# A change to a kernel

A Trainium2 kernel in raw Bass. Each change is traced through the code before it is run; then its result is given, and at the end why.

## The inputs

From the reference program:

~~~python
D_MODEL = 1024
BATCH = 1
SEQ = 256
DEPTH = 2
N_A_LAYERS = DEPTH // 2
N_B_LAYERS = DEPTH - N_A_LAYERS
D_FF = 2816
CHUNK = 128
GMLP_HALF = 2 * D_MODEL
GMLP_GROUPS = 16
GMLP_GROUP_DIM = GMLP_HALF // GMLP_GROUPS
N_HEADS = 8
QK_NOPE = 128
QK_ROPE = 64
V_DIM = 128
KV_RANK = 256
Q_RANK = 512
Q_BLOCK = 128
ROPE_THETA = 10000.0
RMS_EPS = 1e-6
LN_EPS = 1e-5
NEG_INF = -1e30
DEPTH_2 = 1
HEAD_DIM = 64
N_HEADS_FOX = 8
N_HEADS_DSA = 8
N_IDX_HEADS = 8
IDX_DIM = 64
TOPK_MAX = 256
N_BUCKETS = 32
MAX_DISTANCE = 128
EPS = 1e-6
NEG_INF_2 = -1e30
FOX_W = N_HEADS_FOX * HEAD_DIM
DSA_W = N_HEADS_DSA * HEAD_DIM
IDX_Q_W = N_IDX_HEADS * IDX_DIM
IN_SPLITS = (FOX_W, FOX_W, FOX_W, N_HEADS_FOX,
             DSA_W, HEAD_DIM, HEAD_DIM,
             IDX_Q_W, IDX_DIM, N_IDX_HEADS,
             D_MODEL, D_MODEL)
IN_WIDTH = 3 * FOX_W + N_HEADS_FOX + DSA_W + 2 * HEAD_DIM + IDX_Q_W + IDX_DIM + N_IDX_HEADS + 2 * D_MODEL
_drawn_inputs = setup_inputs
def setup_inputs(seed=0):
    out = dict(first_inputs(seed))
    for name, value in second_inputs(seed + 1).items():
        if name != "x":
            out[name + "_2"] = value
    return out
def setup_inputs(seed=0):
    import zlib
    import numpy as np
    out = dict(_drawn_inputs(seed))
    spreads = {}
    factors = {'ffn_post_g': 3.542,
     'mix_pre_g': 2.792,
     'gmlp_ln_g': 6.138,
     'gmlp_ln_b': 6.276,
     'gmlp_b_s': 4.107,
     'kv_norm_g': 4.412,
     'kv_a_norm_g': 4.65,
     'mla_q_norm_g': 8.0,
     'ffn1_norm_2': 8.0,
     'mix_norm_2': 6.732,
     'b_forget_2': 8.0,
     'fox_q_norm_2': 8.0,
     'fox_k_norm_2': 8.0,
     'dsa_q_norm_2': 8.0,
     'dsa_k_norm_2': 8.0,
     'ffn2_norm_2': 22.195,
     'rel_bias_2': 5.154}
    for name, (base, spread) in spreads.items():
        noise = np.random.default_rng([zlib.crc32(name.encode()), seed]).standard_normal(out[name].shape)
        drawn = base * np.exp(spread * noise) if base else spread * noise
        out[name] = __import__('jax').numpy.asarray(drawn.astype(out[name].dtype))
    for name, factor in factors.items():
        out[name] = (out[name] * factor).astype(out[name].dtype)
    return out
~~~

## The kernel

This version passes the check below. Parts that the changes do not touch are left out, as marked.

~~~python
import math
from contextlib import ExitStack
import numpy as np
import concourse.bass as bass
import concourse.mybir as mybir
F32 = mybir.dt.float32
F32R = mybir.dt.float32r
I32 = mybir.dt.int32
ALU = mybir.AluOpType
ACT = mybir.ActivationFunctionType
AX = mybir.AxisListType
P = 128
NB = 2
TOK = NB * P
D = 1024
KT = D // P
BANK = 512
UNIT = 1024
RAW = 5
SPLIT = 10
# ... lines 21 to 28 left out
    def __init__(self, nc, ctx, name, by=1):
        self.sem = ctx.enter_context(nc.semaphore(name))
        self.by, self.n, self.at, self.known = by, 0, {}, False
    def mark(self, *events):
        self.n += self.by
        for event in events:
            self.at[event] = self.n
        return self.by
    def after(self, event):
        return self.at[event] if self.known else self.at.get(event, 1)
# ... lines 39 to 45 left out
        self.n, self.at = [0] * n, {}
    def take(self, event, place=None):
        place = sum(self.n) % len(self.n) if place is None else place
        self.at[event] = place, self.n[place]
# ... lines 50 to 52 left out
    def sem(self, event):
        return self.sems[self.place(event)]
    def former(self, event):
        return self.at.get(event, (0, 0))[1]
    def emptied(self, event):
        return self.former(event) + 1
# ... lines 59 to 61 left out
    def then_inc(self, sem, by):
        return self
    def wait_ge(self, sem, value):
        return self
# ... lines 66 to 113 left out
    def __init__(self, name, source, arrival, chain, lag=None, order=None):
        self.name, self.source, self.arrival, self.chain, self.lag = name, source, arrival, chain, lag
        self.order = order
        self.emptied_by = lambda b: [c for c in chain(b) if isinstance(c, tuple) and c[0] in EMPTIES][0]
        self.units, self.pieces = [], []
    def add(self, units, cols, source=None, arrival=None):
# ... lines 120 to 128 left out
        self.cue = cue
class Chain:
    def __init__(self, b, items, ready, low):
        self.b, self.items, self.ready, self.low, self.part, self.side = b, items, ready, low, 0, 0.0
class Plan:
    def __init__(self):
        self.steps, self.active, self.fillers = [], [], []
        self.clock, self.done = dict.fromkeys(("PE", "ACT", "DVE", "POOL", "DMA"), 0.0), {}
        self.units, self.gain, self.n_hi, self.n_split, self.n_begun, self.n_used, self.over = [], [], 0, 0, 0, 0, set()
# ... lines 138 to 140 left out
    def weights(self, w, ranges, gain=None):
        return self.beside([(w, a, b) for a, b in ranges], gain)
    def beside(self, columns, gain=None):
        width = sum(b - a for _, a, b in columns)
# ... lines 145 to 155 left out
        return self.units[j][0][0].shape[1], sum(w for _, w in self.units[j])
# ... lines 157 to 164 left out
        cue = self.holders[place]
# ... lines 166 to 189 left out
        if cue[0] in TURNS and n == TURNS[cue[0]] % len(parts):
# ... lines 191 to 193 left out
    def emit(self, cue, ready=0.0):
        for n in range(len(self.parts(cue))):
            ready = self.emit_part(cue, n, ready)
        self.done[cue] = ready
    def seen(self, *cue):
        return Seen(cue)
    def chain(self, b, *items, low=False, after=None):
        self.active.append(Chain(b, list(items), self.clock["PE"] if after is None else after, low))
# ... lines 202 to 270 left out
        for _ in range(4):
# ... lines 272 to 312 left out
        self.run([(g, b, i) for b, i in order])
    def run(self, order):
        for g, b, i in order:
            n = len(g.units)
            if g.units[i] == min(g.last_unit(p[4]) for p in g.pieces[-1] + g.pieces[0]):
                self.finish(b)
            if i == 0:
                while not self.pair_free():
                    self.pass_time()
                self.take_pair((*g.name, b), g.emptied_by(b))
            self.wait_for(*{arrival(b, kt)[0] for kt, _, _, _, _, _, arrival in g.pieces[i]})
            self.step((g, b, i))
            self.need(g.units[i])
            us = sum(matmuls(width, 3) for _, _, _, width, _, _, _ in g.pieces[i])
            self.clock["PE"] = max(self.clock["PE"], self.split_done[g.units[i]]) + us
            if b == 1:
                self.used([(g.units[i], None)])
            if i == n - 1:
                self.chain(b, *g.chain(b))
            if self.split_ahead() < 3:
                self.pump()
            self.turn()
            self.pump()
# ... lines 336 to 342 left out
def constants():
# ... lines 344 to 355 left out
    return {"c_packed": packed, "c_inv_freq": np.tile(inv_freq, (P, 1)), "c_onehot": onehot}
def gain_plan(d):
    at, plan = 0, []
# ... lines 359 to 370 left out
def build(nc, d, out):
    ctx = ExitStack()
    with ctx:
# ... lines 374 to 376 left out
        w_raw = sb("w_raw", [P, RAW, UNIT])
        w_hi = sb("w_hi", [P, SPLIT, UNIT], F32R)
        w_lo = sb("w_lo", [P, SPLIT, UNIT], F32R)
        h = sb("h", [P, NB, D])
        work = sb("work", [P, NB, D])
        nT = (sb("nT_hi", [P, KT, TOK], F32R), sb("nT_lo", [P, KT, TOK], F32R))
        post_g = sb("post_g", [P, D])
        second_g = sb("second_g", [P, 2, BANK])
        cst = sb("cst", [P, 6 * P])
# ... lines 386 to 389 left out
        gcol = sb("gcol", [P, n_rows])
        row_of = {name: r for name, r, _ in gains}
        rope = sb("rope", [P, NB, 2, 32])
        ident, flip, mask = cst[:, 0:P], cst[:, P:2 * P], cst[:, 2 * P:4 * P]
        upto, ones = cst[:, 4 * P:5 * P], cst[:, 5 * P:6 * P]
        bias_dram = nc.dram_tensor("bias_rows", [8, 384], F32, kind="Internal").ap()
# ... lines 396 to 407 left out
        hT, th = {}, {}
# ... lines 409 to 469 left out
        def bank(i, a=0, n=BANK):
            return ps[:, i * BANK + a:i * BANK + a + n]
# ... lines 472 to 475 left out
        def r_half(b):
            return stat[:, b, 5:6]
        def signal(name, by=1):
            return Signal(nc, ctx, name, by)
        pairs = Banks(nc, ctx, "pair", 3)
        tbank = Banks(nc, ctx, "tbank", 2)
# ... lines 482 to 487 stand in the diff
        bias_out, bias_in, hg_in = signal("bias_store", 16), signal("bias_load", 16), signal("hg_load", 16)
        out_done = [signal(f"out_store{b}", 16) for b in range(NB)]
        unit_used, turned_out, product = signal("pe_unit"), signal("pe_transposed"), signal("pe_product")
        hi_made, tanh_made, hi_out = signal("w_hi"), signal("act_tanh"), signal("act_hi_out")
# ... lines 492 to 502 stand in the diff
            def arrival(b, kt):
                event = ("nT", stage, b, kt // 4)
                return event, tbank.sem(event), tbank.emptied(event)
            return arrival
        def out_of(ring, *name):
            def arrival(b, kt):
# ... lines 509 to 511 left out
        def nT_items(stage, b):
            return [("nT", stage, b, 0), ("nT", stage, b, 1), ("measure", stage, b)]
        def add_chain(name, post, stage):
            def items(b):
                first = [("post", name, b), ("h_add", name, b)] if post else [("plain_add", name, b)]
                return first + (nT_items(stage, b) if stage else [])
# ... lines 518 to 527 left out
        def ffn_groups(f, planned, post, stage_next, before=None):
            slices, down = planned
            for s, (n, units) in enumerate(slices):
                def items(b, s=s):
                    return [("silu", f, s, b), ("hT", f, s, b)]
                g = Group(("silu", f, s), nT, n_arrival("kv" if before else f"f{f}"), items, 5 if s else None if f else 2)
                g.n = n
                g.add(units, [(0, n, "G"), (n, n, "U")])
                groups["silu", f, s] = g
                if s == 0 and before:
# ... lines 538 to 543 stand in the diff
                    plan.emit(("post_load", f"f{f}"))
                if s == 2 and f == 0:
                    plan.emit(("ws_load",))
                    plan.chain(2, plan.seen("ws_load"), *[("ws_turn", q) for q in range(4)], low=True)
            g = Group(("down", f), hT[f], out_of(tbank, "hT", f), add_chain(f"f{f}", post is not None, stage_next), 7)
            groups["down", f] = g.add(down, [(0, BANK, "D0"), (BANK, BANK, "D1")])
# ... lines 550 to 552 left out
        w_gmlp = [plan.weights(d["gmlp_w_in"][0], [(c, c + D)], R["mix_pre_g"]) for c in (2048, 3072, 0, 1024)]
        w_gmlp_out = plan.weights(d["gmlp_w_out"][0], [(0, D)])
        f_w.append(ffn_plan(1, d["ffn_w_gate"][0, 1], d["ffn_w_up"][0, 1], d["ffn_w_down"][0, 1]))
        w_dkv = plan.weights(d["w_dkv"], [(0, 320)], R["kv_norm_g"])
# ... lines 557 to 564 left out
        w_in, mix_gain = d["w_in_2"], R["mix_norm_2"]
# ... lines 566 to 569 left out
        for c, name in ((GA, "w_branch_a_2"), (GB, "w_branch_b_2")):
            w_gate.append(plan.weights(w_in, [(c, c + D)], mix_gain))
            w_branch.append(plan.weights(d[name], [(0, D)]))
        w_out = plan.weights(d["w_out_2"], [(0, D)])
        f_w.append(ffn_plan(5, d["ffn2_w_gate_2"], d["ffn2_w_up_2"], d["ffn2_w_down_2"]))
        def att_items(stage, b, g, slot):
# ... lines 576 to 586 stand in the diff
                first = [("gelu", "V", s0, b)]
                return first + ([("ln_stats", b)] if s0 == 2 else [])
            return items
        def gu_items(s0):
            def items(b):
                free = [plan.seen("yT", 1, b)] if s0 == 2 else []
                return [plan.seen("ln_affine", s0 + 1, b), *free, ("gelu", "U", s0, b), ("mix", b, s0), ("mix_u", b, s0),
                        ("yT", s0, b), ("yT", s0 + 1, b)]
            return items
        for s0 in (0, 2):
            if s0 == 2:
                items = []
                for s in range(4):
                    for b in range(NB):
# ... lines 601 to 623 left out
        def fill(units, cue, last=False):
# ... lines 625 to 647 left out
        for half_, units in enumerate(w_uq):
# ... lines 649 to 698 left out
        for name, units in w_heads:
# ... lines 700 to 731 left out
        def halves(q):
            return slice(q * BANK, (q + 1) * BANK)
# ... lines 734 to 745 left out
        def att_place(stage, b, slot):
            at = 3 * BANK * (slot // 2) + BANK * b
# ... lines 748 to 757 left out
        def pe_program(e):
# ... lines 759 to 771 left out
            def product3(dst, x, w, start, stop):
                e.matmul(dst, x[0], w[0], start=start, stop=False, skip_group_check=True)
                e.matmul(dst, x[0], w[1], start=False, stop=False, skip_group_check=True)
                return e.matmul(dst, x[1], w[0], start=False, stop=stop, skip_group_check=True)
            waited = {}
            def unit(g, b, i):
                j, event = g.units[i], (*g.name, b)
                if i == 0:
# ... lines 780 to 792 stand in the diff
                    ins = product3(dst, (x[0][:, kt, cols(b)], x[1][:, kt, cols(b)]),
                                   (whi[:, a, c:c + width], wlo[:, a, c:c + width]), starts, stops)
# ... lines 795 to 801 stand in the diff
                event = ("gain_cols", r0)
                tbank.take(event)
                i = 6 + tbank.place(event)
                if tbank.former(event):
                    e.wait_ge(tbank.sem(event), tbank.former(event))
# ... lines 807 to 812 stand in the diff
                transpose(("nT", stage, b, q), [h[:, b, (4 * q + c) * P:(4 * q + c + 1) * P] for c in range(4)])
            def bias_rows():
                event = ("bias_rows",)
                tbank.take(event)
                i = 6 + tbank.place(event)
                e.wait_ge(pos_in.sem, pos_in.all())
                if tbank.former(event):
                    e.wait_ge(tbank.sem(event), tbank.former(event))
                e.matmul(bank(i, 0, 384)[0:8, :], relb[:, :], onehot[:, :], start=True, stop=True,
                         skip_group_check=True).then_inc(product.sem, product.mark(event))
            def hT_turn(f, s, b):
                n = groups["silu", f, s].n
                e.wait_ge(pairs.sem(("silu", f, s, b)), pairs.emptied(("silu", f, s, b)))
                transpose(("hT", f, s, b), [th[f][:, b, c:c + P] for c in range(0, n, P)])
            def ws_turn(q):
                e.wait_ge(ws_in.sem, ws_in.after("ws"))
                transpose(("ws", q), [wsT[:, 4 * q + k, :] for k in range(4)])
            def mix(b, s0):
                if b == 0 and s0 == 0:
                    e.wait_ge(tbank.sem(("ws", 3)), tbank.emptied(("ws", 3)))
                e.wait_ge(ln_made.sem, ln_made.after((s0 + 1, b)))
# ... lines 834 to 839 left out
            def yT_turn(s, b):
                if s % 2 == 0:
                    e.wait_ge(dve_out.sem, dve_out.after(("y", s, b)))
# ... lines 843 to 845 left out
            def cT_turn(b):
                e.wait_ge(dve_out.sem, dve_out.after(("kr", b)))
                transpose(("cT", b), [kv_nat[:, b, 0:128], kv_nat[:, b, 128:256], kv_nat[:, b, 256:384]])
            def kT_part(half_, pair):
                units = w_ukv[half_]
                w = [parts(j) for j, _ in units]
                if pair == 0:
                    e.wait_ge(lo_made.sem, lo_made.after(units[-1][0]))
# ... lines 854 to 856 left out
                dst = take_pair(("kT", half_, pair))[0]
# ... lines 858 to 863 left out
            def v_part(half_, b):
                units = w_ukv[half_]
                w = [parts(j) for j, _ in units]
                dst = take_pair(("v", half_, b))[0].rearrange("p (h c) -> p h c", h=4)
# ... lines 868 to 872 left out
            def qlT_turn(b):
                e.wait_ge(dve_out.sem, dve_out.after(("ql", b)))
                transpose(("qlT", b), [q_nat[:, b, k * P:(k + 1) * P] for k in range(4)])
            def qr_part(half_, b):
                units = w_uq[half_]
                w = [parts(j) for j, _ in units]
                if b == 0:
                    e.wait_ge(lo_made.sem, lo_made.after(units[-1][0]))
                if half_ == 0:
                    e.wait_ge(tbank.sem(("qlT", b)), tbank.emptied(("qlT", b)))
                dst = take_pair(("qr", half_, b))[0][:, 0:256].rearrange("p (h c) -> p h c", h=4)
# ... lines 884 to 887 left out
            def qn_part(half_, pair):
                units = w_uq[half_]
                w = [parts(j) for j, _ in units]
                dst = take_pair(("qn", half_, pair))[0]
# ... lines 892 to 901 left out
            def att_scores(stage, b, g, slot):
# ... lines 903 to 922 left out
                for c in range(2):
                    two = [s[:, score_slot(2 * c + r), :] for r in range(2)]
                    for r in range(2):
# ... lines 926 to 928 left out
                        elif stage == "fox":
                            e.matmul(two[r], fqT[rr, 2 * g + c, cols(b)], fkT[rr, 2 * g + c, 0:nk], start=True, stop=False,
                                     skip_group_check=True)
                        else:
                            e.matmul(two[r], dqT[rr, 2 * g + c, cols(b)], dkT[rr, 0:nk], start=True, stop=False,
                                     skip_group_check=True)
                    for r in range(2):
                        h_, rr = 4 * g + 2 * c + r, slice(64 * r, 64 * r + 64)
                        if stage == "mla":
                            ins = e.matmul(two[r], qrT[rr, 2 * g + c, cols(b)], krT[rr, 0:nk], start=False, stop=True,
                                           skip_group_check=True)
# ... lines 940 to 942 left out
                        else:
                            at = (2 * c + r + 1) * TOK
                            ins = e.matmul(two[r], flip, (bias1, bias2)[g][:, at - nk:at], start=False, stop=True,
                                           skip_group_check=True)
                ins.then_inc(product.sem, product.mark(event))
            def att_turn(stage, b, g, slot):
                p = att_p(stage, b, slot)
                e.wait_ge(dve_out.sem, dve_out.after(("p", stage, b, g)))
                for kb in range(b + 1):
                    transpose(("pT", stage, b, g, kb), [p[:, k, kb * P:(kb + 1) * P] for k in range(4)])
            def att_values(stage, b, g, slot):
# ... lines 954 to 962 left out
                dst = take_pair(event)[0]
# ... lines 964 to 977 left out
            def ikT_turn(b):
                e.wait_ge(dve_out.sem, dve_out.after(("dk", b)))
                transpose(("ikT", b), [small[:, b, 0:128], small[:, b, 128:256]])
            def index(b, q):
# ... lines 982 to 987 left out
                for k in range(4):
                    rr = slice(64 * (k % 2), 64 * (k % 2) + 64)
                    ins = e.matmul(s[:, score_slot(k), :], dqT[rr, 2 * q + k // 2, cols(b)], ikT[rr, 0:nk], start=True, stop=True,
                                   skip_group_check=True)
                ins.then_inc(product.sem, product.mark(event))
            def cum_part(b):
                e.wait_ge(dve_out.sem, dve_out.after(("lf", b)))
                i = take_pair(("cum", b))[0][:, 0:8]
                ins = e.matmul(i, upto, lf[:, b, :], start=True, stop=b == 0, skip_group_check=True)
                if b == 1:
                    ins = e.matmul(i, ones, lf[:, 0, :], start=False, stop=True, skip_group_check=True)
# ... lines 999 to 1002 left out
            def head_turn(name, b):
                e.wait_ge(dve_out.sem, dve_out.after((name, b)))
                transpose((name, b), [nat[:, b, k * P:(k + 1) * P] for k in range(4)])
            def mT_turn(s, b):
                e.wait_ge(dve_out.sem, dve_out.after(("merged", s, b)))
                transpose(("mT", s, b), [gate_b[:, b, halves(s)][:, k * P:(k + 1) * P] for k in range(4)])
            phases = {"gain_cols": gain_cols, "nT": nT_part, "bias_rows": bias_rows, "hT": hT_turn, "ws_turn": ws_turn,
                      "mix": mix, "yT": yT_turn, "cT": cT_turn, "kT": kT_part, "v": v_part, "qlT": qlT_turn,
# ... lines 1011 to 1027 stand in the diff
                    e.wait_ge(unit_used.sem, unit_used.after((j - SPLIT, 1)))
# ... lines 1029 to 1037 stand in the diff
                    ins = e.activation(w_hi[:, j % SPLIT, at], w_raw[:, j % RAW, at], ACT.Copy, scale=gcol[:, row:row + 1])
                ins.then_inc(hi_made.sem, hi_made.mark(j))
            def hi_of(event, dst, kt0, n, b, ring, scale=1.0):
                i = 6 + tbank.place(event) if ring is tbank else 2 * pairs.place(event)
                src = bank(i, 0, n * P).rearrange("p (c t) -> p c t", c=n)
                e.activation(dst[0][:, kt0:kt0 + n, cols(b)], src, ACT.Copy, scale=scale).then_inc(hi_out.sem, hi_out.mark(event))
            def nT_part(stage, b, q):
                event = ("nT", stage, b, q)
                e.wait_ge(turned_out.sem, turned_out.after(event))
                hi_of(event, nT, 4 * q, 4, b, tbank)
            def measure(stage, b):
                if stage == "f0":
                    e.wait_ge(x_in[b].sem, x_in[b].after("x"))
                else:
                    e.wait_ge(*h_done(feeds[stage], b, 1))
                e.activation(work[:, b, :], h[:, b, :], ACT.Square, scale=D ** -0.5,
                             accum_out=r_half(b)).then_inc(squares.sem, squares.mark(("measure", stage, b)))
            def rope_table():
                e.wait_ge(dve_out.sem, dve_out.after(("angle", 1, 1)))
                e.activation(rope[:, :, :, :], ang[:, :, :, :], ACT.Sin).then_inc(act_out.sem, act_out.mark("rope"))
            def silu(f, s, b):
                g = groups["silu", f, s]
                G = banks_of(("silu", f, s, b))[0][:, 0:g.n]
                if s == 0:
                    e.wait_ge(roots.sem, roots.after(("r", "kv" if f == 2 else f"f{f}", b)))
                e.wait_ge(unit_used.sem, unit_used.after((g.last_unit("G"), b)))
                e.activation(th[f][:, b, 0:g.n], G, ACT.Silu, scale=r_(b)).then_inc(tanh_made.sem, tanh_made.mark(("silu", f, s, b)))
# ... lines 1065 to 1074 left out
            def gelu(kind, s0, b):
# ... lines 1076 to 1078 left out
                if kind == "V" and s0 == 0:
                    e.wait_ge(roots.sem, roots.after(("r", "gmlp", b)))
# ... lines 1081 to 1086 left out
                for n in range(2):
                    dst = g_v[:, b, (s0 + n) * BANK:(s0 + n + 1) * BANK] if kind == "V" else us[n][:, b, :]
# ... lines 1089 to 1096 left out
            def kv_out(b):
                g = groups["kv",]
                e.wait_ge(roots.sem, roots.after(("r", "kv", b)))
                e.wait_ge(unit_used.sem, unit_used.after((g.units[-1], b)))
                e.activation(kv_nat[:, b, 0:320], banks_of(("kv", b))[0][:, 0:320], ACT.Copy,
                             scale=r_(b)).then_inc(pairs.sem(("kv", b)), 1)
# ... lines 1103 to 1106 left out
            def krT_part(b):
                event = ("cT", b)
                e.wait_ge(turned_out.sem, turned_out.after(event))
                e.activation(krT[:, cols(b)], bank(6 + tbank.place(event), 256, P), ACT.Copy).then_inc(act_out.sem, act_out.mark(("krT", b)))
            def cT_part(b):
                hi_of(("cT", b), cT, 0, 2, b, tbank)
            def kT_part(half_, pair):
                event, h0 = ("kT", half_, pair), 4 * half_ + 2 * pair
                e.wait_ge(product.sem, product.after(event))
                e.activation(kT[:, h0:h0 + 2, :], banks_of(event)[0].rearrange("p (h t) -> p h t", h=2),
                             ACT.Copy).then_inc(pairs.sem(event), 1)
            def ql_out(b):
                g = groups["ql",]
                e.wait_ge(roots.sem, roots.after(("r", "mla", b)))
                e.wait_ge(unit_used.sem, unit_used.after((g.units[-1], b)))
                e.activation(q_nat[:, b, :], banks_of(("ql", b))[0], ACT.Copy, scale=r_(b)).then_inc(pairs.sem(("ql", b)), 1)
# ... lines 1123 to 1128 left out
            def qn_part(half_, pair):
                event, h0 = ("qn", half_, pair), 4 * half_ + 2 * pair
                e.wait_ge(unit_used.sem, unit_used.after(event))
                e.activation(qT[:, h0:h0 + 2, :], banks_of(event)[0].rearrange("p (h t) -> p h t", h=2),
                             ACT.Copy).then_inc(pairs.sem(event), 1)
            def qr_turn(half_, b):
                event = ("qrT", half_, b)
                src = bank(6 + tbank.place(event), 0, 256).rearrange("p (c t) -> p c t", c=2)
                e.wait_ge(turned_out.sem, turned_out.after(event))
                e.activation(qrT[:, 2 * half_:2 * half_ + 2, cols(b)], src, ACT.Copy).then_inc(tbank.sem(event), 1)
            def att_exp(stage, b, g, slot):
                p, ng, sm = att_p(stage, b, slot), att_stat(slot, 1), att_stat(slot, 2)
                e.wait_ge(dve_out.sem, dve_out.after(("neg", stage, b, g)))
# ... lines 1142 to 1144 left out
            def att_turn(stage, b, g, slot):
                if b:
# ... lines 1147 to 1149 left out
                    e.activation(pT[:, 4:8, :], bank(6 + tbank.place(event)).rearrange("p (k q) -> p k q", k=4),
                                 ACT.Copy).then_inc(tbank.sem(event), 1)
# ... lines 1152 to 1158 left out
            def iq_small(b):
                g = groups["first",]
                e.wait_ge(roots.sem, roots.after(("r", "mix", b)))
                e.wait_ge(unit_used.sem, unit_used.after((g.units[-1], b)))
                e.activation(nat[:, b, :], banks_of(("first", b))[0], ACT.Copy, scale=r_(b)).then_inc(act_out.sem, act_out.mark(("iq", b)))
            def dk_square(b):
                e.wait_ge(dve_out.sem, dve_out.after(("dk_raw", b)))
                e.activation(small[:, b, 256:320], small[:, b, 128:192], ACT.Square, scale=0.125,
                             accum_out=stat[:, b, 12:13]).then_inc(squares.sem, squares.mark(("dk", b)))
            def turned_copy(event, dst, b, scale=1.0):
                e.wait_ge(turned_out.sem, turned_out.after(event))
                e.activation(dst[:, :, cols(b)], bank(6 + tbank.place(event)).rearrange("p (c t) -> p c t", c=4), ACT.Copy,
                             scale=scale).then_inc(tbank.sem(event), 1)
            def iq_part(b):
                turned_copy(("iq", b), dqT, b)
            def ikT_part(b):
# ... lines 1175 to 1178 left out
                e.activation(dkT[:, cols(b)], bank(i, P, P), ACT.Copy).then_inc(tbank.sem(event), 1)
            def lf1(b):
                e.wait_ge(dve_out.sem, dve_out.after(("lf1", b)))
                e.activation(lt[:, b, 1, :], lt[:, b, 1, :], ACT.Exp).then_inc(act_out.sem, act_out.mark(("lf1", b)))
            def lf2(b):
                e.wait_ge(dve_out.sem, dve_out.after(("lf2", b)))
                e.activation(lf[:, b, :], lt[:, b, 2, :], ACT.Ln).then_inc(act_out.sem, act_out.mark(("lf2", b)))
            def index(b, q):
# ... lines 1187 to 1189 left out
                e.activation(att_p("index", b, 2 * q + b), s, ACT.Relu, scale=64.0 ** -0.5).then_inc(pairs.sem(event), 1)
            def head_square(name, b):
                g = groups[name,]
                e.wait_ge(unit_used.sem, unit_used.after((g.units[-1], b)))
                e.activation(nat[:, b, :], banks_of((name, b))[0], ACT.Square, scale=r_(b)).then_inc(squares.sem, squares.mark((name, b)))
# ... lines 1195 to 1198 left out
            def fv_part(b):
                g = groups["fv",]
                e.wait_ge(unit_used.sem, unit_used.after((g.units[-1], b)))
                e.activation(fv[:, b, :], banks_of(("fv", b))[0], ACT.Copy, scale=r_(b)).then_inc(pairs.sem(("fv", b)), 1)
            def gate_part(k, b):
                g = groups["gate", k]
                two = banks_of(("gate", k, b))
                if k == 0:
                    e.wait_ge(roots.sem, roots.after(("r_half", b)))
                e.wait_ge(unit_used.sem, unit_used.after((g.units[-1], b)))
                for n in range(2):
                    ins = e.activation(gates[k][:, b, halves(n)], two[n], ACT.Tanh, scale=r_half(b))
                ins.then_inc(pairs.sem(("gate", k, b)), 1)
# ... lines 1212 to 1214 left out
            phases = {"w_hi": split_hi, "nT": nT_part, "measure": measure, "rope_table": rope_table, "silu": silu, "hT": hT_part, "post": post,
                      "gelu": gelu, "yT": yT_part, "kv_out": kv_out, "kv_square": kv_square,
                      "cT": (krT_part, cT_part), "kT": kT_part, "ql_out": ql_out, "qlT": qlT_part, "qn": qn_part, "qr_turn": qr_turn,
                      "att1": att_exp, "att2": att_turn, "att3": att_out, "iq_small": (iq_small, dk_square), "dk": iq_part, "ikT": ikT_part,
                      "lf1": lf1, "lf2": lf2, "index": index, "head_square": head_square, "head_turn": head_turn, "fv": fv_part,
                      "gate": gate_part, "mT": mT_part}
            for step in plan.steps:
                for cue, n in step.of("ACT"):
# ... lines 1223 to 1229 stand in the diff
                if plan.gain[j] is None:
                    e.tensor_tensor(w_lo[:, j % SPLIT, 0:a * w], w_raw[:, j % RAW, 0:a * w], hi.bitcast(F32),
                                    ALU.subtract).then_inc(lo_made.sem, lo_made.mark(j))
                    return
                for k in range(a):
                    at, row = slice(k * w, (k + 1) * w), plan.gain[j] + k
                    ins = e.scalar_tensor_tensor(out=w_lo[:, j % SPLIT, at], in0=w_raw[:, j % RAW, at], scalar=gcol[:, row:row + 1],
                                                 in1=hi[:, at].bitcast(F32), op0=ALU.mult, op1=ALU.subtract)
                ins.then_inc(lo_made.sem, lo_made.mark(j))
            def lo_of(event, dst, kt0, n, b, ring, scale=1.0):
                i = 6 + tbank.place(event) if ring is tbank else 2 * pairs.place(event)
                src = bank(i, 0, n * P).rearrange("p (c t) -> p c t", c=n)
                e.wait_ge(hi_out.sem, hi_out.after(event))
                e.scalar_tensor_tensor(out=dst[1][:, kt0:kt0 + n, cols(b)], in0=src, scalar=scale,
                                       in1=dst[0][:, kt0:kt0 + n, cols(b)].bitcast(F32), op0=ALU.mult,
                                       op1=ALU.subtract).then_inc(ring.sem(event), 1)
            def gain_cols(r0, r1):
                event = ("gain_cols", r0)
                e.wait_ge(turned_out.sem, turned_out.after(event))
                e.tensor_copy(gcol[:, r0:r1], bank(6 + tbank.place(event), r0, r1 - r0)).then_inc(tbank.sem(event), 1)
# ... lines 1250 to 1252 left out
            def measure(stage, b):
                e.wait_ge(squares.sem, squares.after(("measure", stage, b)))
                e.tensor_scalar(r_half(b), r_half(b), EPS, None, ALU.add).then_inc(means.sem, means.mark(("measure", stage, b)))
            def positions():
                e.wait_ge(pos_in.sem, pos_in.all())
                e.tensor_copy(pos[:, :], pos_i[:, :]).then_inc(chain.sem, chain.mark())
                e.wait_ge(chain.sem, chain.n)
            def angle(b, q):
# ... lines 1261 to 1266 left out
                rest = 2 * math.pi
                for bits in (8, 11, 24):
                    scale = 2.0 ** (bits - 1 - math.floor(math.log2(rest)))
# ... lines 1270 to 1277 left out
                e.tensor_scalar(a, a, 3.1415925, -3.1415925, ALU.min, ALU.max).then_inc(dve_out.sem, dve_out.mark(("angle", b, q)))
            def bias_part():
                event = ("bias_rows",)
                e.wait_ge(product.sem, product.after(event))
                e.tensor_copy(biasr[:, :], bank(6 + tbank.place(event), 0, 384)[0:8, :]).then_inc(tbank.sem(event), 1)
# ... lines 1283 to 1296 left out
            def post_weight(name, b):
# ... lines 1298 to 1300 left out
                if b == 0:
                    e.wait_ge(post_in.sem, post_in.after(name))
# ... lines 1303 to 1305 left out
                e.scalar_tensor_tensor(out=two[1], in0=two[1], scalar=coef, in1=post_g[:, BANK:D], op0=ALU.mult,
                                       op1=ALU.mult).then_inc(dve_out.sem, dve_out.mark(("post", name, b)))
            def h_add(name, b):
# ... lines 1309 to 1311 left out
                e.wait_ge(roots.sem, roots.after((name, b)))
                e.wait_ge(dve_out.sem, dve_out.after(("post", name, b)))
# ... lines 1314 to 1327 left out
            def ws_part(q):
                event = ("ws", q)
                if q == 0:
                    e.wait_ge(rest_in.sem, rest_in.after("rest"))
# ... lines 1332 to 1334 left out
            def gelu(kind, s0, b):
                if kind == "V":
                    event = ("gelu", kind, s0, b)
                    for n in range(2):
# ... lines 1339 to 1342 left out
                        e.bn_stats(bn[:, b, s0 + n, :], g_v[:, b, halves(s0 + n)]).then_inc(chain.sem, chain.mark())
# ... lines 1344 to 1581 left out
            def branch_part(k, b):
                event, x = ("branch", k, b), gates[k][:, b, :]
                two = banks_of(event)
                e.wait_ge(pairs.sem(("gate", k, b)), pairs.emptied(("gate", k, b)))
                e.wait_ge(unit_used.sem, unit_used.after((groups["branch", k].units[-1], b)))
                for n in range(2):
# ... lines 1588 to 1593 left out
                    if k == 1:
# ... lines 1595 to 1599 left out
                        e.tensor_tensor(x[:, halves(n)], x[:, halves(n)], gate_a[:, b, halves(n)],
                                        ALU.add).then_inc(dve_out.sem, dve_out.mark(("merged", n, b)))
# ... lines 1602 to 1615 left out
        def pool_program(e):
# ... lines 1617 to 1622 left out
            e.memset(half[:, 0:8], -0.5).then_inc(zeroed.sem, zeroed.mark())
            settle()
            e.memset(half[:, 8:9], 0.5).then_inc(zeroed.sem, zeroed.mark("half"))
            for name, r, n in gains[1:]:
                e.dma_start(rows[r:r + n, :], flat(d[name]).rearrange("(r p) -> r p", p=P)).then_inc(gain_in.sem, gain_in.mark(name))
            e.dma_start(pos_i[:, :], d["positions"][0, :].rearrange("(b p) -> p b", p=P),
                        allow_slow_non_contiguous=True).then_inc(pos_in.sem, pos_in.mark("pos"))
            e.dma_start(invf[:, :], d["c_inv_freq"]).then_inc(pos_in.sem, pos_in.mark("invf"))
            e.dma_start(onehot[:, :], d["c_onehot"]).then_inc(pos_in.sem, pos_in.mark("onehot"))
            e.dma_start(relb[:, :], d["rel_bias_2"]).then_inc(pos_in.sem, pos_in.mark("bias"))
            def measure(stage, b):
                e.wait_ge(means.sem, means.after(("measure", stage, b)))
                settle()
                e.tensor_tensor(r_(b), r_half(b), half[:, 0:1], ALU.pow).then_inc(roots.sem, roots.mark(("r", stage, b)))
                if stage == "mix":
                    settle()
                    e.tensor_tensor(r_half(b), r_(b), half[:, 8:9], ALU.mult).then_inc(roots.sem, roots.mark(("r_half", b)))
            def root(b, col, event):
                e.wait_ge(means.sem, means.after(event))
                settle()
                e.tensor_tensor(stat[:, b, col:col + 1], stat[:, b, col:col + 1], half[:, 0:1], ALU.pow).then_inc(roots.sem, roots.mark(event))
            def post_load(name):
                former = {"f1": "gmlp_out", "f2": "f1", "mla_out": "f2", "f3": "mla_out"}
                if name in former:
                    e.wait_ge(dve_out.sem, dve_out.after(("post", former[name], 1)))
                gain = d["mix_post_g"][1] if name == "mla_out" else d["ffn_post_g"][int(name[1]) // 2, int(name[1]) % 2]
                e.dma_start(post_g[:, :], gain.partition_broadcast(P)).then_inc(post_in.sem, post_in.mark(name))
# ... lines 1650 to 1653 left out
            def ws_load():
                e.dma_start(wsT[:, :, :], d["gmlp_w_s"][0].rearrange("g t c -> t g c")).then_inc(ws_in.sem, ws_in.mark("ws"))
            def ln_load(s):
                if s == 1:
                    e.wait_ge(dve_out.sem, dve_out.after(("post", "f0", 1)))
                elif s > 1:
                    e.wait_ge(ln_made.sem, ln_made.after((s - 2, 1)))
                for n, name in enumerate(("gmlp_ln_g", "gmlp_ln_b")):
                    e.dma_start(ln_gb[s % 2][:, n, :], d[name][0, halves(s)].partition_broadcast(P)).then_inc(
                        ln_in[s % 2].sem, ln_in[s % 2].mark((s, n)))
            def post_load_after_ln():
                e.wait_ge(ln_made.sem, ln_made.after((3, 1)))
                e.dma_start(post_g[:, :], d["mix_post_g"][0].partition_broadcast(P)).then_inc(post_in.sem, post_in.mark("gmlp_out"))
# ... lines 1667 to 1675 left out
            def head_square(name, b):
# ... lines 1677 to 1679 left out
                e.tensor_tensor(st, st, half[:, 0:8], ALU.pow).then_inc(roots.sem, roots.mark((name, b)))
# ... lines 1681 to 1690 left out
            phases = {"measure": measure, "post": post, "ln_stats": ln_root, "kv_square": kv_root, "ql_out": ql_root,
                      "iq_small": dk_root, "post_load": post_load, "bias_rows": bias_store, "ws_load": ws_load, "ln_load": ln_load,
                      "post_load_after_ln": post_load_after_ln, "mix_loads": mix_loads,
                      "head_square": head_square}
            for step in plan.steps:
                for cue, _ in step.of("POOL"):
                    phases[cue[0]](*cue[1:])
        def sp_program(e):
            e.dma_start(h[:, 0, :], d["x"][0, 0:P, :]).then_inc(x_in[0].sem, x_in[0].mark("x"))
            for j in range(len(plan.units)):
                a, w = plan.shape(j)
                dst = w_raw[:, j % RAW, 0:a * w].rearrange("p (a w) -> p a w", a=a)
                if j >= RAW:
# ... lines 1704 to 1711 stand in the diff
            for b in range(NB):
                e.wait_ge(out_done[b].sem, out_done[b].after("out"))
        for program in (pe_program, act_program, dve_program, pool_program, sp_program):
            program(Rehearsal())
        for s in everything:
            s.restart()
# ... lines 1718 to 1735 left out
~~~

## The check

Each version is built for the chip and then run in the instruction-level simulator with its race detector on. The run must end, and the outputs must be finite and agree with the reference within bounds. A version can fail by a data race, a semaphore race, a deadlock, NaN or inf, wrong values, a read of memory that it has not written, or a refusal by the build. The simulator fills memory that was never written with NaN and refuses most reads of bytes that still belong to an earlier tile. The race detector takes semaphore waits and drains, with what follows from them, as order. Queue order serves between TensorE's matmuls and transposes, except in the row-tile case below; on another engine it does not order a compute instruction's write after an earlier compute instruction's read, whatever the distance. It also counts as data races, when nothing orders them, two engines on one PSUM bank and 32-partition quadrant, reads included; two matmuls from different row tiles of one tiling mode into one bank and quadrant; and two Pool instructions in which different Q7 cores both read or both write the same 16 partitions, the cores being counted from each operand's start partition. A wait on an engine's compute instruction covers its earlier compute instructions. Most reads of SBUF or PSUM bytes last written under another tensor's name are refused, padding included.

## Change 1, to the kernel above

~~~diff
--- before.py
+++ after.py
@@ -482,6 +482,7 @@
         raw = [signal(f"w_raw{k}", 16) for k in range(RAW)]
         x_in = [signal(f"x_load{b}", 16) for b in range(NB)]
         ident_in, rest_in = signal("ident_load", 16), signal("cst_load", 16)
+        gate_in = signal("first_gate", 16)
         gain0_in, gain_in, pos_in = signal("gain0_load", 16), signal("gain_load", 16), signal("pos_load", 16)
         post_in, ws_in = signal("post_load", 16), signal("ws_load", 16)
         ln_in = [signal(f"ln_load{k}", 16) for k in range(2)]
@@ -492,11 +493,12 @@
         squares, act_out, exped = signal("act_squares"), signal("act_out"), signal("act_exp")
         lo_made, chain = signal("w_lo"), signal("dve_chain")
         means, h_added, dve_out = signal("dve_means"), signal("dve_h_added"), signal("dve_out")
+        warm_made = signal("dve_warm")
         roots, zeroed, ln_made = signal("pool_roots"), signal("pool_zeroed"), signal("dve_ln")
-        everything = [pairs, tbank, *raw, *x_in, ident_in, rest_in, gain0_in, gain_in, pos_in, post_in, ws_in, *ln_in,
+        everything = [pairs, tbank, *raw, *x_in, ident_in, rest_in, gate_in, gain0_in, gain_in, pos_in, post_in, ws_in, *ln_in,
                       bias_out, bias_in, hg_in, *out_done, unit_used, turned_out, product, hi_made, tanh_made, hi_out,
                       squares, act_out, exped, lo_made, chain, means, h_added,
-                      dve_out, roots, zeroed, ln_made]
+                      dve_out, roots, zeroed, ln_made, warm_made]
         plan = Plan()
         R = row_of
         def n_arrival(stage):
@@ -538,6 +540,11 @@
                     first = range(len(before.units))
                     plan.run([(before, 0, i) for i in first] + [(g, 0, i) for i in range(6)] + [(before, 1, i) for i in first]
                              + [(g, 0, 6), (g, 0, 7)] + [(g, 1, i) for i in range(8)])
+                elif s == 0 and f == 0:
+                    for q in range(2):
+                        plan.run([(g, 0, q)])
+                        plan.emit(("nT", "f0", 1, q), plan.clock["PE"])
+                    plan.run([(g, b, i - 2 * b) for i in range(2, 10) for b in range(NB) if 0 <= i - 2 * b < 8])
                 else:
                     plan.group(g)
                 if s == 0 and post is not None:
@@ -576,11 +583,13 @@
             a0, a1, a2, a3 = ((f"att{k}", stage, b, g, slot) for k in range(4))
             return [a0, a1, a2, a3]
         plan.step()
+        plan.emit(("nT", "f0", 0, 0), 4.0)
         plan.emit(("gain_cols", 0, n_first))
+        plan.emit(("nT", "f0", 0, 1), 4.0)
         for b in range(NB):
-            plan.chain(b, *nT_items("f0", b), after=4.0 + b)
+            plan.chain(b, plan.seen("nT", "f0", 1, 1), ("measure", "f0", b))
         plan.chain(2, ("gain_cols", n_first, n_rows), ("positions",), ("angle", 0, 0), ("angle", 0, 1), ("angle", 1, 0),
-                   ("angle", 1, 1), ("rope_table",), ("bias_rows",), low=True, after=16.0)
+                   ("angle", 1, 1), ("rope_table",), ("bias_rows",), low=True, after=20.0)
         ffn_groups(0, f_w[0], d["ffn_post_g"][0, 0], "gmlp")
         def gv_items(s0):
             def items(b):
@@ -780,13 +789,15 @@
                     take_pair(event)
                 two = banks_of(event)
                 whi, wlo = parts(j)
-                if b == 0:
+                if b == 0 and j:
                     e.wait_ge(lo_made.sem, lo_made.after(j))
                 for n, (kt, a, c, width, name, x, arrival) in enumerate(g.pieces[i]):
                     source, sem, value = arrival(b, kt)
                     if waited.get(source) is None:
                         waited[source] = True
                         e.wait_ge(sem, value)
+                    if b == 0 and j == 0:
+                        e.wait_ge(lo_made.sem, lo_made.after((0, n)))
                     dst = (two[1] if name in ("U", "D1", "1", "S", "O") else two[0])[:, 0:width]
                     stops = j == g.last_unit(name) and n >= len(g.pieces[i]) - (2 if name in ("D0", "D1") else 1)
                     starts = j == [u for u, p in zip(g.units, g.pieces) if any(q[4] == name for q in p)][0] and a == 0
@@ -795,7 +806,6 @@
                 ins.then_inc(unit_used.sem, unit_used.mark((j, b)))
             def gain_cols(r0, r1):
                 if r0 == 0:
-                    e.wait_ge(ident_in.sem, ident_in.after("ident"))
                     e.wait_ge(gain0_in.sem, gain0_in.after("gain0"))
                 else:
                     e.wait_ge(gain_in.sem, gain_in.all())
@@ -807,6 +817,7 @@
                 e.transpose(bank(i, 0, r1), rows[0:r1, :], ident[0:r1, 0:r1]).then_inc(turned_out.sem, turned_out.mark(event))
             def nT_part(stage, b, q):
                 if stage == "f0":
+                    e.wait_ge(ident_in.sem, ident_in.after("ident"))
                     e.wait_ge(x_in[b].sem, x_in[b].after("x"))
                 else:
                     e.wait_ge(*h_done(feeds[stage], b, q))
@@ -1011,17 +1022,30 @@
                       "qr": qr_part, "qn": qn_part, "qr_turn": qr_turn, "att0": att_scores, "att2": att_turn,
                       "att3": att_values, "dk": iq_turn, "ikT": ikT_turn, "index": index, "cum": cum_part, "cumT": cumT_part,
                       "head_turn": head_turn, "mT": mT_turn}
+            def keep_warm(n):
+                for _ in range(n):
+                    e.matmul(bank(5, 0, 256), th[0][:, 0, 0:P], th[0][:, 0, 0:256], start=True, stop=True, skip_group_check=True)
+            e.wait_ge(warm_made.sem, warm_made.after("warm"))
+            keep_warm(5)
             for step in plan.steps:
                 if step.work:
                     unit(*step.work)
                 for cue, _ in step.of("PE"):
                     phases[cue[0]](*cue[1:])
+                    if cue in (("nT", "f0", 0, 0), ("nT", "f0", 0, 1)):
+                        keep_warm(3 if cue[3] else 2)
         def act_program(e):
             e.dma_start(cst[:, 0:P], d["c_packed"][:, 0:P]).then_inc(ident_in.sem, ident_in.mark("ident"))
             e.dma_start(rows[0:n_first, :], flat(d[gains[0][0]]).rearrange("(r p) -> r p", p=P)).then_inc(gain0_in.sem, gain0_in.mark("gain0"))
-            e.dma_start(h[:, 1, :], d["x"][0, P:2 * P, :]).then_inc(x_in[1].sem, x_in[1].mark("x"))
-            e.dma_start(cst[:, P:], d["c_packed"][:, P:]).then_inc(rest_in.sem, rest_in.mark("rest"))
+            def first_hi():
+                e.wait_ge(tbank.sem(("gain_cols", 0)), tbank.emptied(("gain_cols", 0)))
+                for n, landed in enumerate(((gate_in.sem, gate_in.after("gate")), (raw[0].sem, raw[0].after(0)))):
+                    e.wait_ge(*landed)
+                    e.activation(w_hi[:, 0, halves(n)], w_raw[:, 0, halves(n)], ACT.Copy,
+                                 scale=gcol[:, 0:1]).then_inc(hi_made.sem, hi_made.mark((0, n)))
             def split_hi(j):
+                if j == 0:
+                    return first_hi()
                 a, w = plan.shape(j)
                 e.wait_ge(raw[j % RAW].sem, raw[j % RAW].after(j))
                 if j >= SPLIT:
@@ -1029,9 +1053,7 @@
                 if plan.gain[j] is None:
                     e.activation(w_hi[:, j % SPLIT, 0:a * w], w_raw[:, j % RAW, 0:a * w], ACT.Copy).then_inc(hi_made.sem, hi_made.mark(j))
                     return
-                if plan.gain[j] == 0:
-                    e.wait_ge(tbank.sem(("gain_cols", 0)), tbank.emptied(("gain_cols", 0)))
-                elif plan.gain[j] == R["mix_pre_g"]:
+                if plan.gain[j] == R["mix_pre_g"]:
                     e.wait_ge(tbank.sem(("gain_cols", n_first)), tbank.emptied(("gain_cols", n_first)))
                 for k in range(a):
                     at, row = slice(k * w, (k + 1) * w), plan.gain[j] + k
@@ -1223,7 +1245,16 @@
                     phase = phases[cue[0]]
                     (phase[n] if isinstance(phase, tuple) else phase)(*cue[1:])
         def dve_program(e):
+            e.memset(th[0][:, 0, :], 1.0).then_inc(warm_made.sem, warm_made.mark("warm"))
+            def first_lo():
+                for n in range(2):
+                    e.wait_ge(hi_made.sem, hi_made.after((0, n)))
+                    e.scalar_tensor_tensor(out=w_lo[:, 0, halves(n)], in0=w_raw[:, 0, halves(n)], scalar=gcol[:, 0:1],
+                                           in1=w_hi[:, 0, halves(n)].bitcast(F32), op0=ALU.mult,
+                                           op1=ALU.subtract).then_inc(lo_made.sem, lo_made.mark((0, n), 0))
             def split_lo(j):
+                if j == 0:
+                    return first_lo()
                 a, w = plan.shape(j)
                 hi = w_hi[:, j % SPLIT, 0:a * w]
                 e.wait_ge(hi_made.sem, hi_made.after(j))
@@ -1704,8 +1735,15 @@
                     e.wait_ge(lo_made.sem, lo_made.after(j - RAW))
                 at = 0
                 for src, width in plan.units[j]:
-                    e.dma_start(dst[:, :, at:at + width], src).then_inc(raw[j % RAW].sem, raw[j % RAW].mark(j))
+                    if j == 0 and at == 0:
+                        e.dma_start(dst[:, :, 0:width], src).then_inc(gate_in.sem, gate_in.mark("gate"))
+                    else:
+                        e.dma_start(dst[:, :, at:at + width], src).then_inc(raw[j % RAW].sem, raw[j % RAW].mark(j))
                     at += width
+                if j == 1:
+                    e.dma_start(h[:, 1, :], d["x"][0, P:2 * P, :]).then_inc(x_in[1].sem, x_in[1].mark("x"))
+                if j == RAW - 1:
+                    e.dma_start(cst[:, P:], d["c_packed"][:, P:]).then_inc(rest_in.sem, rest_in.mark("rest"))
             for b in range(NB):
                 e.wait_ge(*h_done("f5", b, 1))
                 e.dma_start(out[0, cols(b), :], h[:, b, :]).then_inc(out_done[b].sem, out_done[b].mark("out"))
~~~

### Trace

1. The hunks, in diff order.
 - New `gate_in` semaphore (step 16); new `warm_made` (step 1). Both are added to `everything`.
 - Group `("silu",0,0)` is run by an explicit order, with nT(1,0) and nT(1,1) emitted between its first units.
 - The opening emissions become nT(0,0), gain_cols, nT(0,1), and chains 0 and 1 keep only `measure`.
 - `unit`: for j=0 the lo wait moves into the piece loop, keyed `(0, n)`.
 - The `ident_in` wait moves from gain_cols to nT of f0.
 - `keep_warm` writes PSUM bank 5, columns 0:256, from `th[0]`.
 - ACT loses two DMAs and gains `first_hi`. DVE gains a memset and `first_lo`.
 - SP splits unit 0 over two semaphores and takes over the h[1] and `cst[:, P:]` loads.

2. Semaphore bookkeeping. `mark(self, *events)` has no count parameter, so is the trailing 0 in `lo_made.mark((0, n), 0)` harmful? It is an event name. For n=0, at[(0,0)]=1 and at[0]=1; for n=1, at[(0,1)]=2 and at[0]=2. Both increments are by 1. After the rehearsal at[0]=2, so SP for j=5, waiting `lo_made.after(j - RAW)`, waits for 2, meaning both halves. PE is built before DVE in the real pass and reads `(0, n)`. The values agree.

3. `hi_made.mark((0, n))` leaves no event 0. The printed readers of `hi_made` are `first_lo`, by `(0, n)`, and `split_lo` for j≥1. No printed line asks for `after(0)`. Unit 1 gets hi value 3, recorded dynamically.

4. Unit 0 shapes. The slice is n=512 with G and U beside each other, width 1024, a=1: eight units of one kt each, consistent with `(g, 0, 6), (g, 0, 7)` in the neighbouring branch. Pieces 0 and 1 are G at columns 0:512 and U at 512:1024, which match `halves(0)` and `halves(1)`. Gain column 0 serves kt=0.

5. Unit 0 loads. The gate DMA brings `gate_in` to 16; the up DMA brings raw[0] to 16. Unit 5's two DMAs bring raw[0] to 48. Could unit 5 meet the wait for 16? SP issues it only after lo_made reaches 2; DVE made that after hi values 1 and 2, and ACT made hi value 2 after its wait on raw[0]. The order is complete, and it also covers ACT's and DVE's reads of `w_raw[:, 0]`.

6. `first_lo` has no raw or gain wait. `hi_made.after((0, n))` supplies both: ACT waited on the DMA and on gain_cols being emptied. gcol is DVE's own earlier write, but the gain_cols increment passed through ACT before DVE's hi wait, so the same-engine read after write has a semaphore.

7. Removed waits. `if plan.gain[j] == 0` also matched kt=0 units of later f0 slices. ACT has passed the same wait in `first_hi` and the semaphore only rises, so those were redundant.
 The ident wait: PE now runs nT(0,0) before gain_cols, and nT waits for `ident_in` first. The later gain_cols and every other transpose follow on PE.

8. tbank slots by PE order: nT(0,0) slot 0, gain_cols slot 1, nT(0,1) slot 0, nT(1,0) slot 1, nT(1,1) slot 0. gain_cols has former 0 and skips its wait. nT(0,1) needs slot 0 at 1, from nT(0,0)'s lo on DVE; nT(1,0) needs slot 1 at 1, from gain_cols. nT(1,1) needs slot 0 at 2. Units 0 to 3 of b=0 wait for slot 0 at 1, units 4 to 7 for slot 0 at 2. Each is produced by an instruction emitted earlier.

9. Can the emission order close a cycle? PE: nT(0,0), gain_cols, nT(0,1), unit(0,0), nT(1,0), unit(0,1), nT(1,1). Unit(0,0) needs lo of unit 0. `run` calls `self.need(g.units[i])` before nT(1,0) is emitted, so ACT and DVE hold unit 0's split ahead of nT(1,0). x_in[1] is issued by SP after j=1, with no blocking wait for j<5. No cycle appears in the printed lines; `need` and `emit_part` are partly left out.

10. The explicit order. `for i in range(2, 10)` with `0 <= i - 2 * b < 8`: i=2 gives (0,2),(1,0); i=7 gives (0,7),(1,5); i=8 gives (1,6); i=9 gives (1,7). With the two single runs, each half gets 0..7 once. At (0,7) `finish(0)` must drain `seen nT(1,1)` and `measure`; nT(1,1) was emitted after (0,1), so the seen item is met. Silu then waits on the roots made by Pool's measure.

11. keep_warm and PSUM. `pairs` has three places over banks 0 to 5, and bank 5 is the second bank of place 2. The first two silu events take places 0 and 1. All ten warm matmuls (5, 2, 3) precede unit(0,0) on PE. Does a later group on place 2 conflict? It writes from the same engine, in queue order, K=128 in both, with its own `starts`. Its readers wait on later PE products. Nobody reads bank 5 before then.

12. keep_warm operands. The memset writes `th[0][:, 0, :]`, PE waits for warm_made=1, and reads 0:128 and 0:256, within a row that silu fills to 512. `hT_turn` transposes th through the F32 identity, so an F32 memset of 1.0 fits. Both are SBUF operands of 128 partitions. Silu's ACT write waits on `unit_used` for unit 7, b=0, which covers the warm reads; PE's wait on the memset carries the write-write order. The allocation of `th[0]` is left out, so an alias with an early scratch buffer cannot be excluded.

13. Moved loads. h[1] still marks `x_in[1]`, awaited by nT and by measure. `cst[:, P:]` marks `rest_in` at j=4, and `ws_part` waits for it by event. SP at j=4 has met no wait, so nothing that rest feeds can hold it. Two more semaphores remain below the 256 on the core, of which some are reserved.

14. Overlap inside unit 0: PE reads `w_hi[:, 0, 0:512]` and `w_lo` of the same columns while ACT and DVE write 512:1024. The bytes are disjoint; U waits for `(0, 1)`=2. For b=1 no lo wait is needed, since PE passed both values at b=0.

15. Weighing. No fault follows from the printed lines. The riskiest new access is PE's read of `th[0]` before its ordinary first write; `e.wait_ge(warm_made.sem, warm_made.after("warm"))` closes its start and silu's `unit_used` wait closes its end. Residual risk lies in the hidden planner lines and the placement of `th[0]`. The forecast is a pass.

Verdict before the run: it passes the check (chance of passing: 82 in 100).

### Result

The version passed the check.

## Why change 1 passed

A near version failed with a semaphore race:

~~~text
SemaphoreRace: Activation (I-1570) waits for semaphore $105 w_raw0 >= 16, which can be met by SP (I-53) (incremented it to 16) and also by SP (I-54) (incremented it to 32): on hardware the wait may pass after either.
~~~

From that version to this one (the hunks that bear on the fault; 2 others are left out):

~~~diff
--- before.py
+++ after.py
@@ -483,4 +483,5 @@
         x_in = [signal(f"x_load{b}", 16) for b in range(NB)]
         ident_in, rest_in = signal("ident_load", 16), signal("cst_load", 16)
+        gate_in = signal("first_gate", 16)
         gain0_in, gain_in, pos_in = signal("gain0_load", 16), signal("gain_load", 16), signal("pos_load", 16)
         post_in, ws_in = signal("post_load", 16), signal("ws_load", 16)
@@ -495,5 +496,5 @@
         warm_made = signal("dve_warm")
         roots, zeroed, ln_made = signal("pool_roots"), signal("pool_zeroed"), signal("dve_ln")
-        everything = [pairs, tbank, *raw, *x_in, ident_in, rest_in, gain0_in, gain_in, pos_in, post_in, ws_in, *ln_in,
+        everything = [pairs, tbank, *raw, *x_in, ident_in, rest_in, gate_in, gain0_in, gain_in, pos_in, post_in, ws_in, *ln_in,
                       bias_out, bias_in, hg_in, *out_done, unit_used, turned_out, product, hi_made, tanh_made, hi_out,
                       squares, act_out, exped, lo_made, chain, means, h_added,
@@ -1034,6 +1040,6 @@
             def first_hi():
                 e.wait_ge(tbank.sem(("gain_cols", 0)), tbank.emptied(("gain_cols", 0)))
-                for n in range(2):
-                    e.wait_ge(raw[0].sem, raw[0].after((0, n)))
+                for n, landed in enumerate(((gate_in.sem, gate_in.after("gate")), (raw[0].sem, raw[0].after(0)))):
+                    e.wait_ge(*landed)
                     e.activation(w_hi[:, 0, halves(n)], w_raw[:, 0, halves(n)], ACT.Copy,
                                  scale=gcol[:, 0:1]).then_inc(hi_made.sem, hi_made.mark((0, n)))
@@ -1729,6 +1735,9 @@
                     e.wait_ge(lo_made.sem, lo_made.after(j - RAW))
                 at = 0
-                for n, (src, width) in enumerate(plan.units[j]):
-                    e.dma_start(dst[:, :, at:at + width], src).then_inc(raw[j % RAW].sem, raw[j % RAW].mark(j, (j, n)))
+                for src, width in plan.units[j]:
+                    if j == 0 and at == 0:
+                        e.dma_start(dst[:, :, 0:width], src).then_inc(gate_in.sem, gate_in.mark("gate"))
+                    else:
+                        e.dma_start(dst[:, :, at:at + width], src).then_inc(raw[j % RAW].sem, raw[j % RAW].mark(j))
                     at += width
                 if j == 1:
~~~

The place most likely to break is unit 0, which is consumed in halves while two DMAs load it. ACT splits columns 0:512 as soon as the first DMA lands. In the near version both DMAs raised `raw[0]` by 16, and ACT waited for `raw[0].after((0, n))`, which is 16 for n=0. The message says exactly this: `w_raw0 >= 16` "can be met by SP (I-53)" and also by SP (I-54). These are likely the gate and up loads of unit 0.

The Trainium skill's DMA page says that completion is not FIFO per issuing engine, and that two DMAs in flight on one semaphore can fill each other's count. The up load, or a mixture of engine completions from both, could therefore release the read of the gate half.

Here the line `if j == 0 and at == 0:` sends the gate load to `gate_in`, and `raw[0]` receives only the up load's 16. `first_hi` waits for `gate_in.after("gate")` and then `raw[0].after(0)`, so each wait for 16 has one possible increment. Unit 5's DMAs also use `raw[0]`, but SP issues them only after `lo_made` reaches unit 0's value, which follows both ACT waits. The deciding rule is in the message, and the skill page supports it. The simulator's pass settles nothing about the chip.

The trace in hindsight. The forecast was right. Step 5 decided it: the gate DMA alone brings `gate_in` to 16, the up DMA alone brings `raw[0]` to 16, and unit 5 lifts it to 48 only after `lo_made` reaches 2. It did not spell out that sharing one semaphore between the halves would have raced. Steps 9 and 12 rested partly on left-out lines: the planner's `need` and `emit_part`, and the allocation of `th[0]`. The pass settles both doubts for this build and simulator run: no cycle appeared, and no refused or racing access to `th[0]`.

To carry over. When a change lets a consumer start on the first of several DMAs that were formerly awaited together, check that each partial wait can be met only by the increments that it counts, since two in flight on one semaphore can fill each other's count.
